# A change to a kernel

A Trainium2 kernel in raw Bass. Each change is traced through the code before it is run; then its result is given, and at the end why.

## The inputs

From the reference program:

~~~python
D_MODEL = 1024
BATCH = 1
SEQ = 256
DEPTH = 1
CHUNK = 64
Q_BLOCK = 128
HEAD_DIM = 64
D_MIX = D_MODEL
SB_HEADS = 8
SB_WIDTH = SB_HEADS * HEAD_DIM
RW_WIDTH = D_MIX - SB_WIDTH
RW_HEADS = RW_WIDTH // HEAD_DIM
DECAY_LORA = 64
AAA_LORA = 64
GATE_LORA = 128
RW_PROJ = 3 * RW_WIDTH + DECAY_LORA + AAA_LORA + GATE_LORA
PROJ_WIDTH = 3 * SB_WIDTH + RW_PROJ
D_FF = 2816
FFN_HALF = 0.5
RMS_EPS = 1e-6
LNX_EPS = 64e-5
GRID_W = 64
CTX_LEN = 256
EPS = 1e-6
N_HEADS = 8
HEAD_DIM_2 = D_MODEL // 16
QK_W = N_HEADS * 2 * HEAD_DIM_2
V_W = N_HEADS * 2 * HEAD_DIM_2
ATTN_SCALE = HEAD_DIM_2 ** -0.5
ROT_FREQS = HEAD_DIM_2 // 4
ROPE_BASE = 10000.0
LAMBDA_STD = 0.1
F_GROUPS = 4
F_GROUP_DIM = D_MODEL // 8
F_W = F_GROUPS * F_GROUP_DIM
Q_OFF = 0
K_OFF = Q_OFF + QK_W
V_OFF = K_OFF + QK_W
F_OFF = V_OFF + V_W
GA_OFF = F_OFF + F_W
GF_OFF = GA_OFF + D_MODEL
PROJ_W = GF_OFF + D_MODEL
N_GROUPS = 4
EXPERTS_PER_GROUP = 4
N_EXPERTS = N_GROUPS * EXPERTS_PER_GROUP
def setup_inputs(seed=0):
    out = dict(first_inputs(seed))
    for name, value in second_inputs(seed + 1).items():
        if name != "x":
            out[name + "_2"] = value
    return out
def setup_inputs(seed=0):
    import zlib
    import numpy as np
    out = dict(_drawn_inputs(seed))
    spreads = {}
    factors = {'sb_q_norm': 3.624,
     'sb_k_norm': 3.914,
     'rw_w2': 5.597,
     'rw_a0': 3.681,
     'rw_k_k': 4.615,
     'rw_k_a': 3.308,
     'rw_ln_w': 3.91,
     'rw_ln_b': 8.0,
     'norm_ffn2': 3.319,
     'b_mod_2': 3.524,
     'norm1_g_2': 8.0,
     'norm2_g_2': 6.545,
     'lam_q1_2': 64.0,
     'lam_k1_2': 64.0,
     'lam_q2_2': 5.192,
     'lam_k2_2': 4.702,
     'subln_g_2': 8.0,
     'b_router_group_2': 8.0,
     'b_router_expert_2': 8.0,
     'final_g_2': 8.106}
    for name, (base, spread) in spreads.items():
        noise = np.random.default_rng([zlib.crc32(name.encode()), seed]).standard_normal(out[name].shape)
        drawn = base * np.exp(spread * noise) if base else spread * noise
        out[name] = __import__('jax').numpy.asarray(drawn.astype(out[name].dtype))
    for name, factor in factors.items():
        out[name] = (out[name] * factor).astype(out[name].dtype)
    return out
~~~

## The kernel

This version passes the check below. Parts that the changes do not touch are left out, as marked.

~~~python
from contextlib import ExitStack
import numpy as np
import concourse.bass as bass
from concourse import mybir
P = 128
F32 = mybir.dt.float32
F32R = mybir.dt.float32r
U32 = mybir.dt.uint32
ACT = mybir.ActivationFunctionType
ALU = mybir.AluOpType
AX_X = mybir.AxisListType.X
T = 256
TT = T // P
D = 1024
KT = D // P
D_FF = 2816
FFC = D_FF // 256
HD = 64
CH = 64
# ... lines 20 to 28 left out
RING = 6
HI_RING = 3
CONSTS = {}
# ... lines 32 to 39 left out
def constant_table():
    c = np.zeros((P, N_CONST), np.float64)
    def put(name, a):
        at, n = CONSTS[name]
# ... lines 44 to 99 left out
    for name, (at, n) in VEC_AT.items():
# ... lines 101 to 110 left out
    for name, (at, n) in ROW_AT.items():
# ... lines 112 to 116 left out
def build(nc, a, out):
    ctx = ExitStack()
    with ctx:
        shared = {
# ... lines 121 to 131 left out
            "pe_rms": [("sbo_ms", 2), ("y_mean", 2), ("y_var", 2)],
            "pe_tail": [("dft_1", 4), ("dft_2", 2), ("route_bias", 1), ("logits_t", 2), ("logits", 1), ("places", 2), ("moe_sum", 4),
                        ],
# ... lines 135 to 140 stand in the diff
                         ("route_max", 1), ("chosen", 1), ("route_diff", 1), ("tables", 10), ("xn_lo", 1)],
        }
        for what, count, tags in (("ss", 2, ("n1", "n2", "n3", "ctx", "n4", "n5", "n6")),
# ... lines 144 to 160 left out
        def S(name):
            group = base.get(name, (name, 0))[0]
            if group not in sems:
                sems[group] = ctx.enter_context(nc.semaphore(group))
            return sems[group]
        def W(name, n):
            before = base.get(name, (name, 0))[1]
            return S(name), n + before if before else n
# ... lines 169 to 179 left out
        gb, gb_r = with_r("gb", [P, 2, D])
# ... lines 181 to 183 left out
        c_pad = sb("c_pad", [P, KT, 32])
        ps = ctx.enter_context(nc.psum_tensor("ps", [P, 8, 512], F32))
        def C(name):
            at, n = CONSTS[name]
            return cst[:, at:at + n]
        def V(name, i=0):
            at, _ = VEC_AT[name]
# ... lines 191 to 197 left out
        ident, ones, head_mean = C("ident"), C("ones"), C("head_mean")
# ... lines 199 to 202 left out
        def rows(n):
            return slot(n).rearrange("p (k n) -> p k n", k=2)
        PAIR, TWICE = 12, 4
        def exp_slot(m, u):
# ... lines 207 to 209 left out
            if m < RING:
                return slot(N_EXP + m)
            return A(11 + 2 * (m - RING), SLOT)
        def exp_loaded(m, u):
            if u and m < TWICE:
                return S(f"w_in_second{m}"), 0
            if m < RING:
                s = (N_EXP + m) % RING
                return S(f"w_in_slot{s}"), 16 * len(range(s, N_EXP, RING))
            return S(f"w_in_more{m - RING}"), 0
        def nth(n, pair, u, per=1):
            return pair * (2 * per) + (u * per + n)
        def hi(n):
            if N_GATES <= n < N_FO:
                if (n - N_GATES) % 2:
# ... lines 225 to 231 stand in the diff
        def n_split(n):
            return n if n < N_WIN else n - (N_FFN2 - N_WIN)
        def win_hi(j):
            block = (23, 21, 17, 25, None, 23, 25, None, 4, 25, 7, None, 5)[j]
            whole = gb_r[:, :, :].rearrange("p g n -> p (g n)") if block is None else AR(block, SLOT)
            return whole.rearrange("p (k n) -> p k n", k=KT)
        def hi_cols(n):
            return hi(n).rearrange("p (k n) -> p k n", k=KT)
        def lo_cols(n):
            return lo(n).rearrange("p (k n) -> p k n", k=KT)
# ... lines 242 to 245 left out
        def at(static, it, per):
            return static if it is None else it * per + static
# ... lines 248 to 258 left out
        N_WIN2 = N_FFN2 + 3 * FFC
        N_GATES = N_WIN2 + 14
        N_FO = N_WIN2 + 22
        N_AO = N_FO + 2
        N_O2 = N_AO + 4
        N_EXP = N_O2 + 4
# ... lines 265 to 282 left out
        xn = A(25, 2048).rearrange("p (t n) -> p t n", t=TT)
# ... lines 284 to 286 left out
        mu_rest = small[:, 56:70]
# ... lines 288 to 311 left out
        level_a = [A(j).rearrange("p (i n) -> p i n", n=CH) for j in (20, 21)]
# ... lines 313 to 341 left out
        gated = A(6, 2048).rearrange("p (t n) -> p t n", t=TT)
        SLOTS = 64
        past = CONSTS["causal"][0] + P
        row_f, zero_blk = cst[0:1, past:past + 1044], cst[:, past + 1044:past + 1172]
# ... lines 346 to 352 left out
        h_sel = A(0, 2048).rearrange("p (k u n) -> p k u n", k=KT, u=2)
# ... lines 354 to 358 left out
        pick_0, pick_s = (A(3, 256, j).rearrange("p (t n) -> p t n", t=TT) for j in (0, 256))
# ... lines 360 to 367 left out
        EPS_COL, LNX_COL = C("eps")[:, 0:1], C("eps")[:, 1:2]
# ... lines 369 to 380 left out
        def _(sp):
            def load(n, src, it=None, per=0):
# ... lines 383 to 385 left out
                sp.dma_start(view, src).then_inc(S(f"w_in_slot{n % RING}"), 16)
# ... lines 387 to 404 left out
            for t in range(TT):
                sp.dma_start(x[:, t, :], a["x"][t * P:(t + 1) * P, :]).then_inc(S(f"x_in{t}"), 16)
# ... lines 407 to 420 left out
            for c in range(4):
                load(N_AO + c, c256("w_attn_out_2", c))
            sp.wait_ge(*W("w_used", N_FO))
            for at_, n, name in ((0, 4, "w_router_group_2"), (4, 16, "w_router_expert_2")):
                for c in range(2):
                    sp.dma_start(w_route[:, 4 * c:4 * c + 4, at_:at_ + n],
                                 a[name].rearrange("(c p k) n -> c p k n", c=2, p=P)[c]).then_inc(S("route_in"), 16)
            sp.dma_start(row_f, a["rows"][:, 0:1044]).then_inc(S("route_in"), 16)
            def load_expert(m, four, u=0):
                w, c = (w_gu[m // 4], m % 4 // 2) if m < 8 else (w_dn, m % 4 // 2)
                src = w.rearrange("(q i) c p k n -> q i c p k n", i=4)[bass.ds(four, 1), 2 * u + m % 2, c, :, :, :].squeeze(0)
                sp.dma_start(exp_slot(m, u).rearrange("p (k n) -> p k n", k=src.shape[1]), src).then_inc(
                    exp_loaded(m, u)[0], 16)
            def next_ones(pair, u, four):
                for m in range(TWICE, PAIR):
                    sp.wait_ge(*W("w_used", nth(N_EXP + m + 1, pair, u, PAIR)))
                    load_expert(m, four, 1 - u)
            def second_ones(pair, u, four):
                for m in range(TWICE):
                    sp.wait_ge(*W("w_used", nth(N_EXP + m + 1, pair, u, PAIR)))
# ... lines 441 to 446 stand in the diff
            load_expert(7, 0)
            sp.wait_ge(*W("y_four", 2))
            load_expert(9, 0)
            for c in range(2, 4):
                load(N_O2 + c, r256("w_out_2", c))
            for m in range(RING):
# ... lines 453 to 464 stand in the diff
            load_expert(2, 0, 1)
# ... lines 466 to 472 stand in the diff
            next_ones(0, 1, 1)
            for pair in range(1, E // 4 - 2):
                next_ones(pair, 0, pair)
# ... lines 476 to 478 left out
            sp.wait_ge(*W("rounds", 1))
            n_r = sp.value_load(n_rounds[0:1, 0:1].bitcast(U32), min_val=1, max_val=4)
            with sp.Fori(E // 4 - 2, n_r * (E // 4) - 1) as pair:
# ... lines 482 to 485 left out
            with sp.Fori(n_r * (E // 4) - 1, n_r * (E // 4)) as pair:
                next_ones(pair, 0, pair % (E // 4))
            for t in range(TT):
                sp.wait_ge(*W("final", t + 1))
                sp.dma_start(out[t * P:(t + 1) * P, :], xn[:, t, :]).then_inc(S("stored"), 16)
            sp.wait_ge(*W("stored", 16 * 2))
        @block.gpsimd
        def _(pool):
            pool.memset(first_eps, EPS).then_inc(S("c_zero"), 1)
            pool.memset(c_pad[:, :, :], 0.0).then_inc(S("c_zero"), 1)
            pool.wait_ge(*W("c_zero", 2))
            pool.wait_ge(*W("c_silu", 1))
            c0 = VEC_AT["c_2"][0]
            for r in range(2):
                pool.tensor_copy(c_pad[:, :, r], vec[:, c0 + 8 * r:c0 + 8 * r + 8]).then_inc(S("c_padded"), 1)
            pool.wait_ge(*W("w_used", N_FFN1 + 3 * FFC))
            pool.memset(r_scan, 1.0).then_inc(S("reset_ones"), 1)
            pool.wait_ge(*W("reset_ones", 1))
            pool.memset(r_scan.rearrange("p (c n) -> p c n", n=CH)[:, :, 0:1], 0.0).then_inc(S("reset_mask"), 1)
            pool.wait_ge(*W("gram_b_masked", 8))
            for m in (inv_t, inv_tt):
                pool.tensor_copy(m, C("eye_st").unsqueeze(1).broadcast_to([P, 16, CH])).then_inc(S("inv_init"), 1)
            for level in range(6):
                if level == 1:
                    pool.wait_ge(*W("gram_k", 4))
                for t in range(TT):
# ... lines 512 to 515 left out
                    pool.tensor_tensor(level_a[level % 2][:, s8, :], ab_t[:, s8, :],
                                       C("levels")[:, level * CH:(level + 1) * CH].unsqueeze(1).broadcast_to(
                                           [P, 8, CH]), ALU.mult).then_inc(S("level_a"), 1)
            pool.wait_ge(*W("inv_x", 12))
            pool.memset(A(20, 2048), 0.0).then_inc(S("u_zero"), 1)
            pool.wait_ge(*W("mod_kept", 3))
            pool.wait_ge(*W("gate_bias", 64))
            for j in range(4):
# ... lines 524 to 531 stand in the diff
                pe.wait_ge(*W(f"w_in_slot{n % RING}", at(16 * (n // RING + 1), it, 16 * per // RING)))
            def split_weight(n, it=None, per=0):
                pe.wait_ge(*W("w_lo", at(n_split(n) + 1, it, per)))
            def mm(out_, lhsT, rhs, start=True, stop=True, group=False):
                return pe.matmul(out_, lhsT, rhs, start=start, stop=stop, skip_group_check=group)
            def norm_transposes(tag, b0=0, src=None):
                for t in range(TT):
                    pe.wait_ge(*W(tag + "_scaled", t + 1))
                    for k in range(KT):
                        if t == 1 and k == KT // 2 and tag in norm_after:
                            pe.wait_ge(*W(tag + "_scaled", 3))
                        m = pe.transpose(ps[:, b0 + k // 2, (k % 2) * T + t * P:(k % 2) * T + (t + 1) * P],
                                         (xn if src is None else src)[:, t, k * P:(k + 1) * P], ident)
# ... lines 545 to 554 left out
            def ffn(n0, tag):
                def half(n, bank, it, first=False):
                    if n == N_FFN1:
                        pe.wait_ge(*W("first_lo", 1))
# ... lines 559 to 569 left out
                    m.then_inc(S("w_used"), 1)
                def down(i, it=None):
                    n = n0 + n_down(i)
                    split_weight(n, it, 6)
                    pe.wait_ge(*W(tag + "_hidden", at(i + 1, it, 2)))
# ... lines 575 to 584 left out
                    m.then_inc(S("w_used"), 1)
# ... lines 586 to 1036 left out
            for c in range(4):
# ... lines 1038 to 1040 left out
                for f, t in [(f, t) for t in range(TT) for f in range(2)] if c == 3 else [
# ... lines 1042 to 1047 left out
                    if c == 3 and (f, t) == (1, 0):
                        m.then_inc(S("row_part"), 1)
                        pe.wait_ge(*W("route_shift", 1))
                        mm(ps[:, 7, 0:20], ones, shift_sum).then_inc(S("route_bias"), 1)
                m.then_inc(S("w_used"), 1)
            for t in range(TT):
                for c in range(2):
                    pe.wait_ge(*W("x4_done", 2 * t + c + 1))
# ... lines 1056 to 1069 left out
            for t in range(TT):
                pe.wait_ge(*(W("logits_kept_v", 1) if t else W("logits_kept_a", 1)))
                m = mm(ps[:, 1, 32 * t:32 * t + 20], logits_t[:, t * P:(t + 1) * P], C("fold")[:, 0:20])
            m.then_inc(S("logits"), 1)
            pe.wait_ge(*W("x4_done", 4))
# ... lines 1075 to 1077 left out
            m.then_inc(S("gathered"), 1)
# ... lines 1079 to 1082 left out
            mm(ps[:, 1, 16:32], ones, sel[:, 0, :], start=False).then_inc(S("places"), 1)
            mm(ps[:, 0, 32:48], ones, sel[:, 0, :], stop=False)
            mm(ps[:, 0, 32:48], ones, sel[:, 1, :], start=False).then_inc(S("places"), 1)
            def scatter(n, h, sem=None):
                for t in range(TT):
                    for j, y in enumerate((y_hi, y_lo)):
# ... lines 1089 to 1097 left out
            def gather_two(ks):
                for k in ks:
# ... lines 1100 to 1102 left out
                                   pick[:, t].rearrange("p u n -> p (u n)"), start=t == 0 and z is xn_hi,
                                   stop=t == 1 and z is xn_lo)
                    if k % 2:
# ... lines 1106 to 1125 stand in the diff
                            expert_weight(4 * w + 2 * c + e, pair, u)
                        for k in range(4):
                            for e in range(2):
                                m = mm(ps[e * SLOTS:(e + 1) * SLOTS, w, :],
                                       h_sel[:, 4 * c + k, 1 - u, e * SLOTS:(e + 1) * SLOTS], two[e][:, k, :],
                                       start=c == 0 and k == 0, stop=c == 1 and k == 3, group=True)
                                if k == 3:
                                    m.then_inc(S("w_used"), 1)
# ... lines 1134 to 1146 left out
                if u == 0:
                    pe.wait_ge(*W("pick_t", n(1)))
                    scatter(n, 0)
                    pe.wait_ge(*W("h_sel_v", pair * 4 + 6))
                    pe.wait_ge(*W("h_sel_a", pair * 4 + 6))
# ... lines 1152 to 1161 left out
                if u == 0:
                    pe.wait_ge(*W("h_sel_v", pair * 4 + 8))
                    pe.wait_ge(*W("h_sel_a", pair * 4 + 8))
                for c in range(2):
# ... lines 1166 to 1168 left out
                    for f in range(2):
                        for h in range(2):
                            for e in range(2):
# ... lines 1172 to 1175 left out
                                if f == 1 and h == 1:
                                    m.then_inc(S("w_used"), 1)
                pe.wait_ge(*W("pick_t", n(2)))
            with pe.Fori(0, n_r * (E // 4)) as pair:
# ... lines 1180 to 1185 stand in the diff
        @block.scalar
        def _(act):
            def f(out_, in_, func, **kw):
                return act.activation(out_, in_, func, **kw)
            def fetch(func):
                f(small[:, 70:71], EPS_COL, func)
            def norm(tag):
                for t in range(TT):
                    first = tag == "n1"
                    act.wait_ge(*(W(f"x_in{t}", 16) if first else W(norm_after[tag], 2 + t)))
                    if t and not first:
                        half, rest = x[:, t, 0:512], x[:, t, 512:1024]
                        f(xn[:, t, 0:512], half, ACT.Square, accum_out=halves_ss[:, 0:1]).then_inc(S(tag + "_ss"), 1)
                        act.wait_ge(*W(tag + "_ss", 2))
                        f(half_mean[:, 0:1], halves_ss[:, 0:1], ACT.Identity, scale=1.0 / D, bias=EPS_COL).then_inc(
                            S(tag + "_ss"), 1)
                        act.wait_ge(*W(norm_after[tag], 4))
                        f(xn[:, t, 512:1024], rest, ACT.Square, accum_out=halves_ss[:, 1:2]).then_inc(
                            S(tag + "_ss"), 1)
                        act.wait_ge(*W(tag + "_ss", 4))
                        f(rstd[:, t:t + 1], halves_ss[:, 1:2], ACT.Sqrt, scale=1.0 / D,
                          bias=half_mean[:, 0:1]).then_inc(S(tag + "_root"), 1)
                    else:
                        f(xn[:, t, :], x[:, t, :], ACT.Square, accum_out=ssum[:, t:t + 1]).then_inc(
                            S(tag + "_ss"), 1)
                        act.wait_ge(*W(tag + "_ss", t + 1))
                        f(rstd[:, t:t + 1], ssum[:, t:t + 1], ACT.Sqrt, scale=1.0 / D,
                          bias=first_eps if first else EPS_COL).then_inc(S(tag + "_root"), 1)
            def norm_cols(tag, gain, shift=None, b0=0, c=1):
                for k in range(4, 8):
                    act.wait_ge(*W(tag + "_turned", k // 2 + 1))
                    f(hall[:, c, k, :], ps[:, b0 + k // 2, (k % 2) * T:(k % 2 + 1) * T], ACT.Identity,
                      scale=gain(k), bias=shift(k) if shift else 0.0).then_inc(S(tag + "_cols_a"), 1)
            def norm_cols_hi(tag, gain):
                for k in range(KT):
                    act.wait_ge(*W(tag + "_turned", k // 2 + 1))
# ... lines 1222 to 1228 stand in the diff
                    else:
                        act.wait_ge(*W("w_used", n - 1))
                elif n_split(n) >= HI_RING and not N_FFN2 <= n < N_FFN2 + HI_RING and n != N_WIN2 + 2:
                    act.wait_ge(*W("w_used", at(n - HI_RING + 1, it, per)))
                f(hi(n), slot(n), ACT.Copy).then_inc(S("w_hi"), 1)
# ... lines 1234 to 1236 left out
            act.wait_ge(*W("c_zero", 1))
# ... lines 1238 to 1246 left out
            f(vec[:, c0:c0 + 16], vec[:, c0:c0 + 16], ACT.Silu).then_inc(S("c_silu"), 1)
            def ffn(n0, tag):
                def chunk(i, it=None):
                    act.wait_ge(*W("w_used", at(n0 + n_gate(i) + 1, it, 6)))
                    if i >= 2:
                        act.wait_ge(*W(tag + "_hidden", at(i - 1, it, 2)))
# ... lines 1253 to 1265 left out
            def high_in(j):
                n = N_WIN + j
                act.wait_ge(*W(f"w_in_slot{n % RING}", 16 * (n // RING + 1)))
                f(win_hi(j), cols(n), ACT.Copy).then_inc(S("win_hi"), 1)
# ... lines 1270 to 1280 left out
            def copy_out(j):
                act.wait_ge(*W("w_used", N_WIN + j + 1))
# ... lines 1283 to 1302 left out
            for k in range(4):
                act.wait_ge(*W("lora_w", k // 2 + 1))
                f(sig_w[:, k, :], ps[:, 4 + k // 2, (k % 2) * T:(k % 2 + 1) * T], ACT.Sigmoid,
                  bias=V("rw_w0", k)).then_inc(S("sig_w"), 1)
            for k in range(4):
                act.wait_ge(*W("lora_a", k // 2 + 1))
                f(av[:, k, :], ps[:, 6 + k // 2, (k % 2) * T:(k % 2 + 1) * T], ACT.Sigmoid,
                  bias=V("rw_a0", k)).then_inc(S("sig_a"), 1)
# ... lines 1311 to 1438 left out
            for t in range(TT):
# ... lines 1440 to 1442 left out
                f(small[:, 24 + t:25 + t], small[:, 22 + t:23 + t], ACT.Sqrt, scale=1.0 / D,
                  bias=EPS_COL).then_inc(S("ctx_root"), 1)
            def mod(j, k):
                return modc[:, 8 * j + k:8 * j + k + 1]
            def ctx_columns():
                act.wait_ge(*W("mod_cols", 3))
                act.wait_ge(*W("ctx_turned", 4))
                for k in range(4, 8):
                    f(ctx_h[:, k, :], ps[:, 4 + k // 2, (k % 2) * T:(k % 2 + 1) * T], ACT.Identity,
                      scale=mod(5, k), bias=mod(4, k)).then_inc(S("ctx_cols_a"), 1)
# ... lines 1453 to 1492 left out
            def attend(h):
                for t in range(TT):
# ... lines 1495 to 1498 left out
                    for i in range(2):
                        f(probs[n % 4][:, i, :], ps[:, 4 + 2 * t + i, :], ACT.Exp, scale=HD ** -0.5,
                          bias=small[:, 28 + 2 * t + i:29 + 2 * t + i],
# ... lines 1502 to 1513 left out
            f(small[:, 32:34], ps[:, 1, 0:2], ACT.Exp).then_inc(S("lam_exp"), 1)
            keep_product(13)
            for h in range(8):
# ... lines 1517 to 1524 left out
                for t in range(TT):
                    act.wait_ge(*W("att_turned", 2 * h + t + 1))
                    if h >= 2 and t == 0:
                        act.wait_ge(*W("att_o", h - 1))
                    f(att_t[h % 2][:, :, t * P:(t + 1) * P], ps[:, 2 + t, :].rearrange("p (k n) -> p k n", k=4),
                      ACT.Copy).then_inc(S("att_t"), 1)
# ... lines 1531 to 1536 left out
            act.wait_ge(*W("heads_sq", 16))
            f(heads_rms, heads_ss, ACT.Sqrt, scale=1.0 / P, bias=EPS_COL).then_inc(S("heads_root"), 1)
            act.wait_ge(*W("att_turned", 16))
            for t in (1, 0):
                for g in range(2):
                    act.wait_ge(*W("dft_1", 2 * (1 - t) + g + 1))
                    f(dft_mid[:, t, 2 * g:2 * g + 2, :], halves(2 * t + g), ACT.Copy).then_inc(S("dft_mid"), 1)
            def heads_high(j):
                act.wait_ge(*W("heads_turned", j + 1))
                f(heads_hi[:, 2 * j:2 * j + 2, :], halves(4 + j), ACT.Copy, scale=small[:, 44:45]).then_inc(
# ... lines 1547 to 1553 left out
            for g in range(2):
# ... lines 1555 to 1557 left out
                f(four_t[:, 2 * g:2 * g + 2, :], halves(g), ACT.Copy).then_inc(S("four_t"), 1)
                act.wait_ge(*W("four_t", g + 1))
                f(four_hi[:, 2 * g:2 * g + 2, :], four_t[:, 2 * g:2 * g + 2, :], ACT.Copy).then_inc(S("four_hi"), 1)
            heads_high(2)
            heads_high(3)
            split(N_AO)
            for m in (gf, ga):
                f(m, m, ACT.Sigmoid).then_inc(S("gates_sig"), 1)
            for n in range(N_AO + 1, N_O2):
                split(n)
            for c in range(4):
                s2 = slice(2 * c, 2 * c + 2)
# ... lines 1570 to 1576 stand in the diff
            act.wait_ge(*W("y_zero", 3))
            for sem, n in (("y_full", 2), ("y_hi", 2), ("y_lo", 2), ("pick_t", 1)):
                act.sem_inc(S(sem), n)
            fetch(ACT.Sqrt)
            act.wait_ge(*W("route_bias", 1))
            f(logit_bias, ps[:, 7, 0:20], ACT.Copy).then_inc(S("route_c0"), 1)
            for t in range(TT):
                act.wait_ge(*W("x4_done", 2 * t + 2))
                f(xn[:, t, :], x[:, t, :], ACT.Square, accum_out=ssum[:, t:t + 1]).then_inc(S("n5_ss"), 1)
                act.wait_ge(*W("n5_ss", t + 1))
                f(rstd[:, t:t + 1], ssum[:, t:t + 1], ACT.Sqrt, scale=1.0 / D, bias=EPS_COL).then_inc(
                    S("n5_root"), 1)
                if t == 0:
                    for c in range(2):
                        act.wait_ge(*W("n5_turned", c + 1))
                        f(x4_t[:, 4 * c:4 * c + 4, 0:P], ps[:, 4 + c, :].rearrange("p (k n) -> p k n", k=4),
                          ACT.Copy).then_inc(S("n5_cols_a"), 1)
            act.wait_ge(*W("logits_t", 1))
            f(logits_t[:, 0:P], ps[:, 0, 0:P], ACT.Copy).then_inc(S("logits_kept_a"), 1)
            for t in range(TT):
                act.wait_ge(*W("n5_inv", t + 1))
                f(xn[:, t, :].rearrange("q (c k p) -> q c k p", c=2, k=4),
                  x[:, t, :].rearrange("q (c p k) -> q c k p", c=2, k=4), ACT.Copy,
                  scale=rstd[:, t:t + 1]).then_inc(S("n5_scaled"), 1)
# ... lines 1601 to 1605 left out
            act.wait_ge(*W("rounds", 1))
            n_r = act.value_load(n_rounds[0:1, 0:1].bitcast(U32), min_val=1, max_val=4)
            def select(ks):
# ... lines 1609 to 1618 stand in the diff
                act.wait_ge(*W("w_used", n(N_EXP + 4, 12)))
                f(by_twos(hs, "f p"), by_twos(ps[:, 0, :], "p f"), ACT.Silu).then_inc(S("hs_silu"), 1)
                if u == 0:
                    act.wait_ge(*W("gathered", pair * 4 + 5))
                    select((2, 3))
                act.wait_ge(*W("hs_turned", n(1)))
                f(hs_t, ps[:, 0, :].rearrange("p (k n) -> p k n", k=4), ACT.Copy).then_inc(S("hs_t"), 1)
                if u == 0:
                    act.wait_ge(*W("gathered", pair * 4 + 7))
                    select((6, 7))
                for h in range(2):
                    act.wait_ge(*W("y_full", n(h + 3, 2)))
                    f(y_hi[:, h, :], y_e[:, h, :], ACT.Copy).then_inc(S("y_hi"), 1)
            with act.Fori(0, n_r * (E // 4)) as pair:
# ... lines 1633 to 1638 stand in the diff
                    act.wait_ge(*W("moe_sum", n))
                    f(gated[:, t, h * 512:(h + 1) * 512], ps[:, 4 + 2 * t + h, :], ACT.Square,
                      accum_out=halves_ss[:, 2 * h + t:2 * h + t + 1]).then_inc(S("n6_ss"), 1)
                    act.wait_ge(*W("n6_ss", n))
                    if h == 0:
                        f(half_mean[:, t:t + 1], halves_ss[:, t:t + 1], ACT.Identity, scale=1.0 / D,
                          bias=EPS_COL).then_inc(S("n6_mean"), 1)
                    else:
                        act.wait_ge(*W("n6_mean", t + 1))
                        f(rstd[:, t:t + 1], halves_ss[:, 2 + t:3 + t], ACT.Sqrt, scale=1.0 / D,
                          bias=half_mean[:, t:t + 1]).then_inc(S("n6_root"), 1)
        @block.vector
        def _(v):
            steps = [0]
            def link(ins):
                steps[0] += 1
                ins.then_inc(S("v_step"), 1)
                v.wait_ge(*W("v_step", steps[0]))
            stt, ts, tt = v.scalar_tensor_tensor, v.tensor_scalar, v.tensor_tensor
            def norm_rows(tag):
                for t in range(TT):
                    v.wait_ge(*W(tag + "_root", t + 1))
                    link(v.reciprocal(rstd[:, t:t + 1], rstd[:, t:t + 1]))
                    for part in ((slice(0, 512), slice(512, 1024)) if t and tag != "n1" else (slice(0, D),)):
                        ts(xn[:, t, part], x[:, t, part], rstd[:, t:t + 1], None, ALU.mult).then_inc(
                            S(tag + "_scaled"), 1)
            def split(n, it=None, per=0):
                v.wait_ge(*W("w_hi", at(n_split(n) + 1, it, per)))
# ... lines 1667 to 1682 left out
            def add_rows(tag, used, scale):
                parts_of = {"x1_done": 0, "x2_done": 2, "x3_done": 4}
                for t, h in ((0, 0), (0, 1), (1, 0), (1, 1)):
                    v.wait_ge(*(W("row_part", parts_of[tag] + t + 1) if t + h < 2 else W("w_used", used)))
                    s = slice(h * 512, (h + 1) * 512)
                    stt(x[:, t, s], ps[:, 4 + 2 * t + h, :], scale, x[:, t, s], ALU.mult, ALU.add).then_inc(S(tag), 1)
# ... lines 1689 to 1942 left out
            def mod(j, k):
                return modc[:, 8 * j + k:8 * j + k + 1]
# ... lines 1945 to 2025 left out
            v.wait_ge(*W("heads_root", 1))
# ... lines 2027 to 2043 left out
            for c in range(2):
                v.wait_ge(*W("w_used", N_FO + c + 1))
# ... lines 2046 to 2048 left out
            split(N_AO + 2)
            for c in range(4):
                s2 = slice(2 * c, 2 * c + 2)
                if c == 0:
                    split(N_AO + 3)
                v.wait_ge(*W("w_used", N_AO + c + 1))
                link(tt(ga[:, s2, :], ga[:, s2, :], ps[:, 4 + c, :].rearrange("p (f n) -> p f n", f=2), ALU.mult))
                tt(y_mix[:, s2, :], y_mix[:, s2, :], ga[:, s2, :], ALU.add).then_inc(S("y_mix"), 1)
                split(N_O2 + c)
# ... lines 2058 to 2060 left out
            v.wait_ge(*W("gates_kept", 16))
            v.wait_ge(*W("route_in", 80))
            v.wait_ge(*W("w_zero", 1))
            of_mod = lambda j: modc[:, 8 * j:8 * j + 8].unsqueeze(2).broadcast_to([P, KT, 20])
            tt(w_gain[:, :, 0:20], w_route, of_mod(3), ALU.mult).then_inc(S("route_w"), 1)
            link(tt(w_shift, w_route, of_mod(2), ALU.mult))
            link(v.tensor_reduce(shift_sum, w_shift.rearrange("p k n -> p n k"), AX_X, ALU.add))
            tt(shift_sum[0:1, :], shift_sum[0:1, :], row_f[:, 1024:1044], ALU.add).then_inc(S("route_shift"), 1)
            for t in range(TT):
# ... lines 2070 to 2077 stand in the diff
                              ps[:, 6 + c, :].rearrange("p (k n) -> p k n", k=4)).then_inc(S("n5_cols_v"), 1)
            for t in range(TT):
                v.wait_ge(*W("n5_root", t + 1))
                v.reciprocal(rstd[:, t:t + 1], rstd[:, t:t + 1]).then_inc(S("n5_inv"), 1)
            v.wait_ge(*W("logits_t", 2))
            v.tensor_copy(logits_t[:, P:2 * P], ps[:, 2, 0:P]).then_inc(S("logits_kept_v"), 1)
# ... lines 2084 to 2086 left out
            b16 = lambda m: m.unsqueeze(2).broadcast_to([P, TT, 16])
            b4 = lambda m: m.unsqueeze(2).broadcast_to([P, TT, 4])
            rev16 = C("rev").unsqueeze(1).broadcast_to([P, TT, 16])
            rev4 = C("rev")[:, 0:4].unsqueeze(1).broadcast_to([P, TT, 4])
# ... lines 2091 to 2157 left out
            def build_pick(o, i):
                for t in range(TT):
                    for e in range(2):
                        p_ = pos_tab[:, bass.ds(i * 4 + (2 * e + t), 1)]
                        m = ts(o[:, t, e * SLOTS:(e + 1) * SLOTS], C("iota"), p_, None, ALU.is_equal)
# ... lines 2163 to 2166 left out
            def build_pick_s(i):
                for t in range(TT):
                    for e in range(2):
                        p_ = pos_tab[:, bass.ds(i * 4 + (2 * e + t), 1)]
                        ts(pick_s[:, t, e * SLOTS:(e + 1) * SLOTS], C("iota"), p_, None, ALU.is_equal)
                v.tensor_copy(gates_now, gate_tab[:, bass.ds(i * 4, 4)]).then_inc(S("picked_s"), 1)
            def select(ks):
                for k in ks:
                    ts(h_sel[:, k], ps[:, 2, (k % 2) * T:(k % 2 + 1) * T].rearrange("p (u n) -> p u n", u=2), mod(3, k),
                       mod(2, k), ALU.mult, ALU.add).then_inc(S("h_sel_v"), 1)
            build_pick(pick_0, 0).then_inc(S("picked_0"), 1)
            v.wait_ge(*W("places", 2))
            link(v.tensor_reduce(rt(22, 1), ps[:, 0, 32:48], AX_X, ALU.max))
            for r in range(1, 4):
                m = ts(rt(23, 4)[:, r:r + 1], rt(22, 1), float(SLOTS * r), None, ALU.is_gt)
            link(m)
# ... lines 2183 to 2192 stand in the diff
            v.wait_ge(*W("tables", 5))
            build_two(0)
            v.wait_ge(*W("route_exp", 2))
            link(v.tensor_reduce(r1(17), r4(7), AX_X, ALU.add))
            link(ts(r1(18), r1(9), 1.0, None, ALU.add))
# ... lines 2198 to 2205 left out
            ts(gate_tab[:, 128:136], C("iota")[:, 0:8], 0.0, None, ALU.mult).then_inc(S("tables"), 1)
            v.wait_ge(*W("tables", 10))
            build_pick_s(0)
            v.wait_ge(*W("gathered", 3))
            v.wait_ge(*W("xn_hi", 1))
            tt(xn_lo, xn, xn_hi, ALU.subtract).then_inc(S("xn_lo"), 1)
            v.wait_ge(*W("rounds", 1))
            n_r = v.value_load(n_rounds[0:1, 0:1].bitcast(U32), min_val=1, max_val=4)
            def turn(pair, u):
                n = lambda a, per=1: nth(a, pair, u, per)
                v.wait_ge(*W("w_used", n(N_EXP + 8, 12)))
                v.wait_ge(*W("hs_silu", n(1)))
                tt(by_twos(hs, "f p"), by_twos(hs, "f p"), by_twos(ps[:, 1, :], "p f"), ALU.mult).then_inc(S("hs"), 1)
                if u == 0:
                    v.wait_ge(*W("gathered", pair * 4 + 4))
                    select((0, 1))
                    v.wait_ge(*W("gathered", pair * 4 + 6))
                    select((4, 5))
                    v.wait_ge(*W("gathered", pair * 4 + 7))
# ... lines 2225 to 2232 left out
                v.wait_ge(*W("w_used", n(N_EXP + 12, 12)))
                for h in range(2):
                    v.wait_ge(*W("y_lo", n(h + 1, 2)))
                    stt(y_e[:, h, :], ps[:, 2 + h, :], gate_s, gb[:, 1, h * 512:(h + 1) * 512], ALU.mult,
                        ALU.mult).then_inc(S("y_full"), 1)
                for h in range(2):
                    v.wait_ge(*W("y_hi", n(h + 3, 2)))
                    tt(y_lo[:, h, :], y_e[:, h, :], y_hi[:, h, :], ALU.subtract).then_inc(S("y_lo"), 1)
# ... lines 2241 to 2247 stand in the diff
                stt(xn[:, t, :].rearrange("p (b n) -> p b n", b=2), ps[:, 4 + 2 * t:6 + 2 * t, :], rstd[:, t:t + 1],
                    gb[:, 0, :].rearrange("p (b n) -> p b n", b=2), ALU.mult, ALU.mult).then_inc(S("final"), 1)
def kernel(**inputs):
# ... lines 2251 to 2254 left out
    arrays = {"consts": constant_table(), "vectors": vectors, "rows": row_table}
# ... lines 2256 to 2259 left out
    out = nc.dram_tensor("out", (T, D), F32, kind="ExternalOutput").ap()
    build(nc, aps, out)
    r = run_bass_kernel_spmd(nc, [{"in_" + k: m for k, m in arrays.items()}], core_ids=[0])
    return r.results[0]["out"].reshape(1, T, D)
~~~

## The check

Each version is built for the chip and then run in the instruction-level simulator with its race detector on. The run must end, and the outputs must be finite and agree with the reference within bounds. A version can fail by a data race, a semaphore race, a deadlock, NaN or inf, wrong values, a read of memory that it has not written, or a refusal by the build. The simulator fills memory that was never written with NaN and refuses most reads of bytes that still belong to an earlier tile. The race detector takes semaphore waits and drains, with what follows from them, as order. Queue order serves between TensorE's matmuls and transposes, except in the row-tile case below; on another engine it does not order a compute instruction's write after an earlier compute instruction's read, whatever the distance. It also counts as data races, when nothing orders them, two engines on one PSUM bank and 32-partition quadrant, reads included; two matmuls from different row tiles of one tiling mode into one bank and quadrant; and two Pool instructions in which different Q7 cores both read or both write the same 16 partitions, the cores being counted from each operand's start partition. A wait on an engine's compute instruction covers its earlier compute instructions. Most reads of SBUF or PSUM bytes last written under another tensor's name are refused, padding included.

## Change 1, to the kernel above

~~~diff
--- before.py
+++ after.py
@@ -135,6 +135,12 @@
                         "dve_mix": [("cum", 2), ("kk_raw", 4), ("bonus_prod", 1), ("kk_unit", 1), ("b_bar", 1), ("k_bar", 1),
                         ("arz", 4), ("bonus_v", 1), ("q_ready", 1), ("v_tok", 4), ("kn", 1), ("gram_b_masked", 8),
                         ("gram_k_masked", 8)],
+            "pool_all": [("c_zero", 2), ("c_padded", 2), ("reset_ones", 1), ("reset_mask", 1), ("inv_init", 2),
+                         ("level_a", 12), ("u_zero", 1), ("gates_biased", 4), ("w_zero", 1)],
+            "act_once": [("c_silu", 1), ("ctx_high", 1), ("n4_high", 1), ("lam_exp", 1), ("heads_root", 1),
+                         ("logits_kept_a", 1)],
+            "dve_once": [("first_lo", 1), ("mu_rest", 1), ("q_gain", 1), ("ctx_lo", 1), ("n4_lo", 1),
+                         ("logits_kept_v", 1), ("picked_0", 1), ("rounds", 1)],
             "dve_out": [("sb_out", 4), ("y_centred", 2), ("rw_out", 1)],
             "dve_tail": [("lam_prod", 1), ("head_gain", 1), ("y_four", 2), ("y_mix", 4),
                          ("route_w", 1), ("route_shift", 1), ("n5_inv", 2),
@@ -225,7 +231,7 @@
                     past = CONSTS["causal"][0] + P
                     return cst_r[:, past:past + SLOT]
                 return hall_r[:, 0].rearrange("p k n -> p (k n)")
-            blocks = (15, 13, 17) if n < N_WIN2 else (15, 0, 17) if n < N_GATES else (11, 21, 6)
+            blocks = (15, 13, 17) if n < N_WIN2 else (15, 0, 17) if n < N_GATES else (0, 8, 6)
             return AR(blocks[n % HI_RING], SLOT)
         def lo(n):
             return ring_r[:, (n % RING) * SLOT:(n % RING + 1) * SLOT]
@@ -441,6 +447,9 @@
                     load_expert(m, four, u)
             sp.wait_ge(*W("att_a", 16))
             load_expert(10, 0)
+            load_expert(11, 0)
+            sp.wait_ge(*W("att_o", 8))
+            load_expert(6, 0)
             for c in range(2):
                 load(N_O2 + c, r256("w_out_2", c))
             sp.wait_ge(*W("w_used", N_FO + 2))
@@ -453,12 +462,9 @@
                 sp.wait_ge(*W("w_used", N_EXP + m - RING + 1))
                 load_expert(m, 0)
                 if m == 1:
+                    load_expert(0, 0, 1)
                     sp.wait_ge(*W("y_mix", 4))
                     load_expert(8, 0)
-            load_expert(6, 0)
-            load_expert(11, 0)
-            sp.wait_ge(*W("w_used", N_AO + 4))
-            load_expert(0, 0, 1)
             sp.wait_ge(*W("x4_done", 4))
             load_expert(1, 0, 1)
             sp.wait_ge(*W("logits_t", 2))
@@ -466,7 +472,6 @@
             sp.wait_ge(*W("gathered", 1))
             sp.wait_ge(*W("n5_scaled", 2))
             load_expert(3, 0, 1)
-            sp.dma_start(gb[:, 0, :], a["rows"][:, 0:D].broadcast_to([P, D])).then_inc(S("final_gain"), 16)
             second_ones(0, 0, 1)
             next_ones(0, 0, 0)
             second_ones(0, 1, 1)
@@ -524,8 +529,15 @@
                 gates = mod_rows.rearrange("p (v n) -> p v n", n=256)[32 * j:32 * j + 1, 2:6:3, :]
                 pool.tensor_tensor(gates, gates, gate_bias[32 * j:32 * j + 1, :, :], ALU.add).then_inc(
                     S("gates_biased"), 1)
-            pool.wait_ge(*W("heads_sq", 16))
-            pool.memset(c_pad[:, :, :], 0.0).then_inc(S("w_zero"), 1)
+            pool.wait_ge(*W("gates_kept", 16))
+            for c in range(4):
+                n = N_O2 + c
+                pool.wait_ge(*W(f"w_in_slot{n % RING}", 16 * (n // RING + 1)))
+                pool.tensor_tensor(rows(n), rows(n), gb[:, 0, :].unsqueeze(1).broadcast_to([P, 2, D]),
+                                   ALU.mult).then_inc(S("o2_gained"), 1)
+                if c == 0:
+                    pool.wait_ge(*W("heads_sq", 16))
+                    pool.memset(c_pad[:, :, :], 0.0).then_inc(S("w_zero"), 1)
         @block.tensor
         def _(pe):
             def weight(n, it=None, per=0):
@@ -1106,20 +1118,21 @@
                         m.then_inc(S("gathered"), 1)
             pe.wait_ge(*W("picked_0", 1))
             pe.wait_ge(*W("n5_scaled", 2))
-            for b, ks in enumerate(((0, 1, 4, 5), (2, 3, 6, 7))):
-                for j, k in enumerate(ks):
-                    for t in range(TT):
-                        m = mm(ps[:, 2 + b, j * P:(j + 1) * P], xn[:, t, k * P:(k + 1) * P], pick_0[:, t, :],
-                               start=t == 0, stop=t == 1)
-                m.then_inc(S("gathered"), 1)
-            pe.wait_ge(*W("rounds", 1))
+            for k in range(KT):
+                if k == 4:
+                    pe.wait_ge(*W("rounds", 1))
+                for t in range(TT):
+                    m = mm(ps[:, (2, 3, 0, 1)[k // 2], (k % 2) * P:(k % 2 + 1) * P], xn[:, t, k * P:(k + 1) * P],
+                           pick_0[:, t, :], start=t == 0, stop=t == 1)
+                if k % 2:
+                    m.then_inc(S("gathered" if k >= 4 else "first_rows"), 1)
             n_r = pe.value_load(n_rounds[0:1, 0:1].bitcast(U32), min_val=1, max_val=4)
             def turn(pair, u):
                 n = lambda a, per=1: nth(a, pair, u, per)
                 for w in range(2):
                     for c in range(2):
                         if w == 0:
-                            pe.wait_ge(*W("h_sel_v", pair * 4 + (8 if u else 2 * c + 2)))
+                            pe.wait_ge(*W("h_sel_v", pair * 4 + (8 if u else 4)))
                             pe.wait_ge(*W("h_sel_a", pair * 4 + (8 if u else 2 * c + 2)))
                         two = [exp_slot(4 * w + 2 * c + e, u).rearrange("p (k n) -> p k n", k=4) for e in range(2)]
                         for e in range(2):
@@ -1180,6 +1193,8 @@
                 for u in range(2):
                     turn(pair, u)
             for h in range(2):
+                mm(ps[:, h, :], ones[0:1, :], row_f[:, h * 512:(h + 1) * 512]).then_inc(S("gain_rows"), 1)
+            for h in range(2):
                 if h == 0:
                     pe.wait_ge(*W("pick_t", n_r * (E // 2) + 1))
                 scatter(lambda a, per: n_r * (E // 2 * per) + a, h, "moe_sum")
@@ -1222,7 +1237,10 @@
                     f(h_hi[:, k, :], ps[:, 4 + k // 2, (k % 2) * T:(k % 2 + 1) * T], ACT.Copy,
                       scale=gain(k)).then_inc(S(tag + "_hi"), 1)
             def split(n, it=None, per=0):
-                act.wait_ge(*W(f"w_in_slot{n % RING}", at(16 * (n // RING + 1), it, 16 * per // RING)))
+                if N_O2 <= n < N_EXP:
+                    act.wait_ge(*W("o2_gained", n - N_O2 + 1))
+                else:
+                    act.wait_ge(*W(f"w_in_slot{n % RING}", at(16 * (n // RING + 1), it, 16 * per // RING)))
                 if N_GATES <= n < N_FO:
                     if n < N_GATES + 2:
                         act.wait_ge(*W("roped", 8))
@@ -1570,7 +1588,7 @@
                 split(N_O2 + c)
                 act.wait_ge(*W("y_mix", c + 1))
                 f(y_mix_hi[:, s2, :], y_mix[:, s2, :], ACT.Copy).then_inc(S("y_mix_hi"), 1)
-            act.wait_ge(*W("w_used", N_AO))
+            act.wait_ge(*W("w_used", N_O2 + 2))
             for o in (y_hi, y_lo):
                 f(o, cst[:, 0:1024].rearrange("p (h n) -> p h n", h=2), ACT.Copy, scale=0.0).then_inc(S("y_zero"), 1)
             f(pick_t, cst[:, 0:256].rearrange("p (t n) -> p t n", t=TT), ACT.Copy, scale=0.0).then_inc(S("y_zero"), 1)
@@ -1609,10 +1627,10 @@
                 for k in ks:
                     f(h_sel[:, k], ps[:, 3, (k % 2) * T:(k % 2 + 1) * T].rearrange("p (u n) -> p u n", u=2),
                       ACT.Identity, scale=mod(3, k), bias=mod(2, k)).then_inc(S("h_sel_a"), 1)
-            act.wait_ge(*W("gathered", 3))
-            for j, k in enumerate((2, 3, 6, 7)):
-                f(h_sel[:, k, 1, :], ps[:, 3, j * P:(j + 1) * P], ACT.Identity, scale=mod(3, k),
-                  bias=mod(2, k)).then_inc(S("h_sel_a"), 1)
+            for k in (2, 3, 6, 7):
+                act.wait_ge(*(W("gathered", 3) if k >= 4 else W("first_rows", 2)))
+                f(h_sel[:, k, 1, :], ps[:, 1 if k >= 4 else 3, (k % 2) * P:(k % 2 + 1) * P], ACT.Identity,
+                  scale=mod(3, k), bias=mod(2, k)).then_inc(S("h_sel_a"), 1)
             f(xn_hi, xn, ACT.Copy).then_inc(S("xn_hi"), 1)
             def turn(pair, u):
                 n = lambda a, per=1: nth(a, pair, u, per)
@@ -1633,6 +1651,9 @@
                 for u in range(2):
                     turn(pair, u)
             fetch(ACT.Sqrt)
+            for h in range(2):
+                act.wait_ge(*W("gain_rows", h + 1))
+                f(gb[:, 0, h * 512:(h + 1) * 512], ps[:, h, :], ACT.Copy).then_inc(S("gain_kept"), 1)
             for h in range(2):
                 for t in range(TT):
                     n = 2 * h + t + 1
@@ -2070,8 +2091,7 @@
                 v.wait_ge(*(W("w_used", N_O2 + 4) if t else W("row_part", 7)))
                 for h in range(2):
                     s = slice(h * 512, (h + 1) * 512)
-                    link(tt(gated[:, t, s], ps[:, 2 * t + h, :], gb[:, 0, s], ALU.mult))
-                    tt(x[:, t, s], x[:, t, s], gated[:, t, s], ALU.add).then_inc(S("x4_done"), 1)
+                    tt(x[:, t, s], ps[:, 2 * t + h, :], x[:, t, s], ALU.add).then_inc(S("x4_done"), 1)
             for c in range(2):
                 v.wait_ge(*W("n5_turned", 3 + c))
                 v.tensor_copy(x4_t[:, 4 * c:4 * c + 4, P:2 * P],
@@ -2183,10 +2203,10 @@
             link(v.tensor_reduce(rt(22, 1), rt(23, 4)[:, 1:4], AX_X, ALU.add))
             link(ts(rt(22, 1), rt(22, 1), 1.0, None, ALU.add))
             v.tensor_copy(n_rounds.bitcast(U32), rt(22, 1)).then_inc(S("rounds"), 1)
-            v.wait_ge(*W("gathered", 2))
-            for j, k in enumerate((0, 1, 4, 5)):
-                ts(h_sel[:, k, 1, :], ps[:, 2, j * P:(j + 1) * P], mod(3, k), mod(2, k), ALU.mult,
-                   ALU.add).then_inc(S("h_sel_v"), 1)
+            for k in (0, 1, 4, 5):
+                v.wait_ge(*(W("gathered", 2) if k >= 4 else W("first_rows", 1)))
+                ts(h_sel[:, k, 1, :], ps[:, 0 if k >= 4 else 2, (k % 2) * P:(k % 2 + 1) * P], mod(3, k), mod(2, k),
+                   ALU.mult, ALU.add).then_inc(S("h_sel_v"), 1)
             for r in range(1, 4):
                 ts(tab(pos_tab, r), tab(pos_tab, 0), -float(SLOTS * r), None, ALU.add).then_inc(S("tables"), 1)
             ts(pos_tab[:, 128:144], C("iota")[:, 0:16], 0.0, None, ALU.mult).then_inc(S("tables"), 1)
@@ -2241,7 +2261,7 @@
             with v.Fori(0, n_r * (E // 4)) as pair:
                 for u in range(2):
                     turn(pair, u)
-            v.wait_ge(*W("final_gain", 16))
+            v.wait_ge(*W("gain_kept", 2))
             for t in range(TT):
                 v.wait_ge(*W("n6_root", t + 1))
                 link(v.reciprocal(rstd[:, t:t + 1], rstd[:, t:t + 1]))
~~~

### Trace

1. Hunks in order.
- Groups `pool_all`, `act_once` and `dve_once` merge single-use semaphores.
- `hi` for n >= N_GATES moves from blocks 11/21/6 to 0/8/6.
- SP loads experts 11, 6 and (0, u=1) earlier.
- The `final_gain` DMA goes.
- Pool multiplies the four O2 slots by `gb[:, 0]`, and `w_zero` moves inside that loop.
- PE's first gather goes to banks 2, 3, 0, 1 with `first_rows`; the `h_sel_v` wait changes.
- PE makes `gain_rows` in banks 0 and 1.
- ACT's O2 split waits `o2_gained`; the y-zero wait becomes N_O2+2; ACT's first selects move; ACT writes `gain_kept`.
- DVE's x4 loses the gain multiply; its first selects move; the final wait changes.

2. Groups. Pool's printed order is c_zero 2, c_padded 2, reset_ones, reset_mask, inv_init 2, level_a 6x2=12, u_zero, gates_biased 4, w_zero: this matches the list. ACT prints c_silu, lam_exp, heads_root, logits_kept_a in order; ctx_high and n4_high are left out. DVE prints logits_kept_v, picked_0, rounds in order; its first five are left out. No printed member is incremented by a second engine.

3. `hi` blocks. Do they collide with y_hi/y_lo or h_sel? The residue is needed. The previous tuples are (15,13,17) then (15,0,17); the split exempts `n != N_WIN2 + 2` from the ring wait, which fits the one index whose block is new, so N_WIN2+2 is 1 mod 3. Then N_FO = N_WIN2+22 is 0, and N_O2 = N_WIN2+28 is 0. O2's chunks take blocks 0, 8, 6, 0. Even gate chunks return `hall_r` and odd ones `cst_r`, so only N_FO onward is affected.

4. The last user of block 8 is O2+1. The zeroing of y_hi/y_lo now waits `W("w_used", N_O2 + 2)`, which means O2+1 is consumed. DVE's lo split reads hi before `w_lo`, which PE needs before `w_used`, so that read is covered too. Where y_hi sits is left out, but this wait fits block 8.

5. `h_sel = A(0, 2048)` shares blocks 0 and 1 with O2+3's hi. ACT and DVE write it only after x4_done 4, which follows `W("w_used", N_O2 + 4)`. That closes the late end. At the early end N_FO's split waits w_used N_FO-2, past all N_WIN2 users of block 0. Who held block 8 in attention is left out.

6. SP moves. Expert 11 takes A(21) and expert 6 A(11); hi no longer uses either. Their waits are att_a 16 and att_o 8; the views there are left out. Expert (0, u=1) formerly followed the whole m loop and an explicit w_used N_AO+4. Now it follows m == 1, whose wait is N_EXP+1-6+1 = N_EXP-4 = N_O2 = N_AO+4. The same threshold that the old code named still stands before it; the incidental later waits are gone, and its slot is not printed.

7. Pool gain. `rows(n)` is [P, 2, 1024] and gb broadcasts over k, so column n gets gate n: this equals multiplying the product's columns afterwards. Both operands are fp32 SBUF at partition 0, legal for GpSimd. The slot load is waited for; ACT's split waits `o2_gained`, DVE's follows `w_hi`, and the slot's next DMA waits `w_used` (m=2 waits N_O2+1 for the slot of O2+0). gb is waited for by gates_kept 16, the count DVE also waits for.

8. Can this deadlock? O2+0's load comes after att_a, att_o 8 and ring reuse of N_FO's slot. None of those printed stages waits for w_zero, which DVE awaits only after y_mix. O2+2 and O2+3 load after N_FO+2 and y_four 2; PE consumption of earlier chunks needs no Pool step beyond the one in front. There is no cycle.

9. First gather. k=0,1 go to bank 2 (first_rows 1), k=2,3 to bank 3 (2), k=4,5 to bank 0 (gathered 2), k=6,7 to bank 1 (gathered 3). The total remains 3, so pair*4+4 onward stays right. Before bank 0 PE waits `rounds`, which DVE raises after reducing `ps[:, 0, 32:48]` and, in order, its earlier reads; DVE raises it before waiting first_rows, so nothing cycles. ACT's read of bank 0 is covered by logits_kept_a. ACT's route_exp input is left out; the name route_diff fits SBUF, but that is not shown.

10. Does the first turn overwrite bank 0 too early? w=0 writes bank 0, and DVE still reads k=4,5 there. The wait is now `h_sel_v` >= 4 at pair 0, covering both. Bank 1 is written at w=1, after c=1's h_sel_a >= 4. For pair 1 the wait is 8, equal to 4 initial plus 4 from pair 0; u=1 waits pair*4+8. The last pair has the same arithmetic. Data for c=0 (k 0 to 3) needs h_sel_v 2 and h_sel_a 2: satisfied.

11. x4. The intermediate `gated` write is gone with its link; `tt(x, ps, x)` has one PSUM input and writes exactly in place. The product now carries the gate from the weights.

12. Final gain. `row_f` holds rows[:, 0:1044], whose first 1024 are what the removed DMA broadcast. PE's ordering after that DMA comes through DVE's route_in 80, then rounds. K=1, M=128, N=512 fills one bank and 1.0 times the row gives the gain. Banks 0 and 1: the last hs_t and hs reads are already ahead of PE's down products, and pick_t n(2) equals 8*n_r+1 at the last turn.

13. ACT writes gb[:, 0] after o2_gained 4, which orders Pool's reads; DVE no longer reads it in x4 and waits gain_kept 2 at the end. gain_rows precedes the scatter on PE and ACT takes it before n6, so no waits cross. Whether any hidden view overwrites row_f is not printed.

14. No printed line fails. The riskiest new access is the first turn's write of bank 0 over rows being selected; `(8 if u else 4)` closes it. Remaining doubt is the earlier loads and blocks 8, 11 and 21 against unseen attention views. A pass is forecast, with a data race as the most likely alternative.

Verdict before the run: it passes the check (chance of passing: 76 in 100).

### Result

The version passed the check. It also gave the right result on a Trainium2 chip.

## Why change 1 passed

A near version failed with a data race:

~~~text
PsumBankConflict: PSUM bank conflict (core 0): Activation READ(ps) and the earlier DVE READ(ps) both use PSUM bank 2, partitions 0-31, and nothing orders them: the earlier instruction is DVE instruction #602 and engine Activation is only synchronized with DVE instructions through #600.
[cut]
~~~

From that version to this one:

~~~diff
--- before.py
+++ after.py
@@ -1119,11 +1119,12 @@
             pe.wait_ge(*W("picked_0", 1))
             pe.wait_ge(*W("n5_scaled", 2))
-            for b, ks in enumerate((range(4), range(4, 8))):
-                for j, k in enumerate(ks):
-                    for t in range(TT):
-                        m = mm(ps[:, 2 + b, j * P:(j + 1) * P], xn[:, t, k * P:(k + 1) * P], pick_0[:, t, :],
-                               start=t == 0, stop=t == 1)
-                m.then_inc(S("gathered"), 1)
-            pe.wait_ge(*W("rounds", 1))
+            for k in range(KT):
+                if k == 4:
+                    pe.wait_ge(*W("rounds", 1))
+                for t in range(TT):
+                    m = mm(ps[:, (2, 3, 0, 1)[k // 2], (k % 2) * P:(k % 2 + 1) * P], xn[:, t, k * P:(k + 1) * P],
+                           pick_0[:, t, :], start=t == 0, stop=t == 1)
+                if k % 2:
+                    m.then_inc(S("gathered" if k >= 4 else "first_rows"), 1)
             n_r = pe.value_load(n_rounds[0:1, 0:1].bitcast(U32), min_val=1, max_val=4)
             def turn(pair, u):
@@ -1132,5 +1133,5 @@
                     for c in range(2):
                         if w == 0:
-                            pe.wait_ge(*W("h_sel_v", pair * 4 + (8 if u else 2 * c + 2)))
+                            pe.wait_ge(*W("h_sel_v", pair * 4 + (8 if u else 4)))
                             pe.wait_ge(*W("h_sel_a", pair * 4 + (8 if u else 2 * c + 2)))
                         two = [exp_slot(4 * w + 2 * c + e, u).rearrange("p (k n) -> p k n", k=4) for e in range(2)]
@@ -1628,7 +1629,7 @@
                       ACT.Identity, scale=mod(3, k), bias=mod(2, k)).then_inc(S("h_sel_a"), 1)
             for k in (2, 3, 6, 7):
-                act.wait_ge(*W("gathered", 2 + k // 4))
-                f(h_sel[:, k, 1, :], ps[:, 2 + k // 4, (k % 4) * P:(k % 4 + 1) * P], ACT.Identity, scale=mod(3, k),
-                  bias=mod(2, k)).then_inc(S("h_sel_a"), 1)
+                act.wait_ge(*(W("gathered", 3) if k >= 4 else W("first_rows", 2)))
+                f(h_sel[:, k, 1, :], ps[:, 1 if k >= 4 else 3, (k % 2) * P:(k % 2 + 1) * P], ACT.Identity,
+                  scale=mod(3, k), bias=mod(2, k)).then_inc(S("h_sel_a"), 1)
             f(xn_hi, xn, ACT.Copy).then_inc(S("xn_hi"), 1)
             def turn(pair, u):
@@ -2204,7 +2205,7 @@
             v.tensor_copy(n_rounds.bitcast(U32), rt(22, 1)).then_inc(S("rounds"), 1)
             for k in (0, 1, 4, 5):
-                v.wait_ge(*W("gathered", 2 + k // 4))
-                ts(h_sel[:, k, 1, :], ps[:, 2 + k // 4, (k % 4) * P:(k % 4 + 1) * P], mod(3, k), mod(2, k), ALU.mult,
-                   ALU.add).then_inc(S("h_sel_v"), 1)
+                v.wait_ge(*(W("gathered", 2) if k >= 4 else W("first_rows", 1)))
+                ts(h_sel[:, k, 1, :], ps[:, 0 if k >= 4 else 2, (k % 2) * P:(k % 2 + 1) * P], mod(3, k), mod(2, k),
+                   ALU.mult, ALU.add).then_inc(S("h_sel_v"), 1)
             for r in range(1, 4):
                 ts(tab(pos_tab, r), tab(pos_tab, 0), -float(SLOTS * r), None, ALU.add).then_inc(S("tables"), 1)
~~~

The easiest break is the first selection of gathered rows. DVE scales k = 0, 1, 4, 5 and ACT scales k = 2, 3, 6, 7, with nothing ordering the two engines. Two engines on one PSUM bank and quadrant conflict even when both only read; the check and the message state this, and the Trainium skill's PSUM page says the same of the hardware.

The near version put k = 0 to 3 in bank 2 and k = 4 to 7 in bank 3, so both engines read each bank. Its message names Activation and DVE reads of bank 2: likely ACT's k = 2 or 3 against DVE's k = 0 or 1.

The passing version uses `(2, 3, 0, 1)[k // 2]`. DVE reads banks 2 and 0, ACT banks 3 and 1, so each bank has one reader. Using banks 0 and 1 needs two more orders. `W("rounds", 1)` at k == 4 follows DVE's reduction of `ps[:, 0, 32:48]` and its earlier reads. `(8 if u else 4)` holds the first turn's write of bank 0 until DVE has read k = 4 and 5. Bank 1 is written at w = 1, after `h_sel_a` reaches 4. Before the change the split was also one reader per bank: bank 2 for DVE, bank 3 for ACT.

The trace in hindsight. The forecast was right; Steps 9 and 10 decided it: the bank for each k, the rounds wait, and the raised `h_sel_v` wait. They never set ACT's reads against DVE's within one bank, the pairing on which the near version failed, so the central risk closed only by implication. Steps 2, 4, 5, 6, 9 and 13 left parts to unprinted lines, and step 3 inferred the ring residue from `n != N_WIN2 + 2`. The pass settles in the simulator the doubts about attention views in blocks 8, 11 and 21, the early expert loads, the `route_exp` input and `row_f`; the chip run adds a right result.

To carry over. When gathered columns are regrouped across PSUM banks, list for each bank every engine that reads it, and keep one reader per bank and quadrant or order the readers. Then check that the next matmul into each newly used bank waits for that reader's last count.
